# A change to a kernel

A Trainium2 kernel in raw Bass. Each change is traced through the code before it is run; then its result is given, and at the end why.

## The inputs

From the reference program:

~~~python
D_MODEL = 1024
BATCH = 1
SEQ = 512
DEPTH = 1
D_MIX = D_MODEL
D_MLSTM = D_MIX // 2
D_POOL = D_MIX - D_MLSTM
N_MLSTM_HEADS = 4
HEAD_DIM = D_MLSTM // N_MLSTM_HEADS
POOL_WINDOWS = (2, 4, 8, 16)
N_POOL_GROUPS = len(POOL_WINDOWS)
POOL_GROUP_DIM = D_POOL // N_POOL_GROUPS
N_DIRS = 2
N_GATE_COLS = N_DIRS * 2 * N_MLSTM_HEADS
D_IN_PROJ = 4 * D_MLSTM + N_GATE_COLS + D_POOL
D_FF = 4 * D_MODEL
CHUNK = 128
EPS = 1e-6
SSD_EXPAND = 2
D_INNER = SSD_EXPAND * D_MODEL
SSD_HEAD_DIM = 64
SSD_HEADS = D_INNER // SSD_HEAD_DIM
SSD_GROUPS = 4
SSD_HEADS_PER_GROUP = SSD_HEADS // SSD_GROUPS
SSD_STATE = 128
SSD_CONV = 4
SSD_CHUNK = 128
SSD_CONV_DIM = D_INNER + 2 * SSD_GROUPS * SSD_STATE
MLA_HEADS = 16
MLA_Q_LORA = 256
MLA_KV_LORA = 128
MLA_NOPE = 64
MLA_ROPE = 32
MLA_QK_DIM = MLA_NOPE + MLA_ROPE
MLA_V_DIM = 64
MLA_WIDTH = MLA_HEADS * MLA_V_DIM
ROPE_THETA = 10000.0
ATTN_Q_BLOCK = 128
D_FF_2 = 2816
FFN_CONV = 3
NORM_EPS = 1e-6
OFF_Z = D_INNER
def setup_inputs(seed=0):
    out = dict(first_inputs(seed))
    for name, value in second_inputs(seed + 1).items():
        if name != "x":
            out[name + "_2"] = value
    return out
def setup_inputs(seed=0):
    import zlib
    import numpy as np
    out = dict(_drawn_inputs(seed))
    spreads = {}
    factors = {'b_igate': 8.0,
     'g_head': 4.433,
     'norm_mix_g_2': 3.298,
     'conv_ssd_b_2': 4.123,
     'ssd_norm_g_2': 19.63,
     'q_a_norm_g_2': 8.0,
     'kv_a_norm_g_2': 8.0,
     'q_norm_g_2': 8.0,
     'k_norm_g_2': 8.0,
     'gate_b_2': 8.0,
     'norm_ffn_g_2': 11.54,
     'conv_ffn_b_2': 12.9,
     'd_skip_2': 42.096}
    for name, (base, spread) in spreads.items():
        noise = np.random.default_rng([zlib.crc32(name.encode()), seed]).standard_normal(out[name].shape)
        drawn = base * np.exp(spread * noise) if base else spread * noise
        out[name] = __import__('jax').numpy.asarray(drawn.astype(out[name].dtype))
    for name, factor in factors.items():
        out[name] = (out[name] * factor).astype(out[name].dtype)
    return out
~~~

## The kernel

This version passes the check below. Parts that the changes do not touch are left out, as marked.

~~~python
import numpy as np
import concourse.bass as bass
import concourse.mybir as mybir
P = 128
S = 512
D = 1024
KT = D // P
TOK = S // P
EPS = 1e-6
H1, DH = 4, 128
G1 = 36
WINDOWS = (2, 4, 8, 16)
SSD_H, SSD_P, SSD_G, XS_T, BC_T, TAPS = 32, 64, 4, 16, 8, 4
QH, QK, NOPE, ROPE, VD = 16, 96, 64, 32, 64
HU = 8
UP_T, TAPS_F = 22, 3
PAD = 8
SLAB = 16 * P
PHASES = [("q", 2), ("k", 2), ("v", 2), ("o", 2), ("u", 2), ("out", 4), ("ff1a", 8), ("ff2a", 8), ("ff1b", 8),
          ("ff2b", 8), ("misc", 2), ("xbc", 12), ("z", 8), ("gates", 8), ("ssd", 8), ("uq", 2), ("ukv", 2),
          ("mla", 4), ("wo", 4), ("upa", 16), ("downa", 8), ("upb", 6), ("downb", 4)]
WIDE = ("ff2a", "ff2b", "ssd", "downa")
OWN_BANKS = ("uq", "ukv")
SLAB0, SLABS, FREED, N_SLABS, _freed, _freed_wide = {}, {}, {}, 0, 0, 2
for _name, _n in PHASES:
    SLAB0[_name], SLABS[_name] = N_SLABS, _n
    N_SLABS += _n
    if _name in WIDE:
        FREED[_name], _freed_wide = _freed_wide, _freed_wide + _n
    elif _name not in OWN_BANKS:
        FREED[_name], _freed = _freed, _freed + 2 * _n
COLS, N_COLS = {}, 0
# ... lines 33 to 39 left out
def build(nc, x_d, slabs_d, ada_d, cols_d, gate_w_d, pool_w_d, consts_d, inv_d, rope_d, qkg_d, out_d):
    f32, f32r, bf16 = mybir.dt.float32, mybir.dt.float32r, mybir.dt.bfloat16
    ALU, ACT, AX = mybir.AluOpType, mybir.ActivationFunctionType, mybir.AxisListType
    base = (nc.sbuf_base + 31) // 32 * 32
    K = 1024
    def at(name, shape, dt, offset):
        return nc.alloc_sbuf_tensor_at(name, [P] + shape, dt, offset=base + offset)
# ... lines 47 to 51 left out
    h_hi, h_lo = h[:, 0:KT, :], h[:, KT:, :]
    A = 96 * K
    Z = A + 106 * K
    cols = at("cols", [N_COLS], f32, Z)
    consts = at("consts", [4, P], f32, Z + 1920)
    ident, keep_up, keep_low, causal = (consts[:, n, :] for n in range(4))
    mod = at("mod", [48], f32, Z + 3968)
    gain = at("gain", [16], f32, Z + 4160)
    small = at("small", [16], f32, Z + 4224)
    eps, c_act = small[:, 0:1], small[:, 8:16]
    mean = at("mean", [P], f32, Z + 4288)
    ones = at("ones", [P], f32, Z + 4800)
    kr_col = at("kr_col", [TOK, ROPE], f32, Z + 5312)
# ... lines 65 to 70 left out
    UW = S + 2 * PAD
# ... lines 72 to 98 left out
    xbc = at("xbc", [XS_T + BC_T, S], f32, A)
# ... lines 100 to 104 left out
    sm = at("sm", [1280], f32, A + 88 * K)
    p2 = at("p2", [2, 1280], f32, A + 93 * K)
    drow = at("drow", [4, S], f32, A + 88 * K)
    acum = at("acum", [S], f32, A + 103 * K)
    nac_col = at("nac_col", [TOK, SSD_H], f32, A + 105 * K)
    dt_col = at("dt_col", [TOK, SSD_H], f32, A + 105 * K + 512)
    rope = at("rope", [2, TOK, ROPE // 2], f32, A + 87 * K)
    qk_g = at("qk_g", [2, QK], f32, A + 104 * K)
    zt = at("zt", [2, S], f32, A + 88 * K)
    ys_hi = at("ys_hi", [XS_T, S], f32r, A + 56 * K)
    ys_lo = at("ys_lo", [XS_T, S], f32r, A)
    mix = at("mix", [8, S], f32, A + 32 * K)
    gm = at("gm", [8, S], f32, A + 88 * K)
    q2 = at("q2", [QH, S], f32, 64 * K)
    k2 = at("k2", [QH, S], f32, A)
# ... lines 120 to 123 left out
    tsq = at("tsq", [HU, QK], f32, A + 84 * K)
    trope = at("trope", [4, HU, ROPE // 2], f32, A + 54 * K)
    stat = at("stat", [3, HU], f32, A + 87 * K + 512)
    p3 = [at(f"p3_{n}", [1280], f32, A + (72, 48)[n] * K) for n in range(2)]
    pt = [at(f"pt_{n}", [1280], f32, A + (77, 82)[n] * K) for n in range(2)]
    mx = at("mx", [2, 3, TOK], f32, A + 87 * K + 640)
    mask16 = at("mask16", [2, P], bf16, A + 55 * K)
    att = at("att", [QH, S], f32r, 64 * K)
    ao = at("ao", [S], f32, A + 53 * K)
    mt = at("mt", [S], f32, A + 84 * K)
    mm_hi = at("mm_hi", [8, S], f32r, A)
    mm_lo = at("mm_lo", [8, S], f32r, A + 16 * K)
    sq_l = at("sq_l", [2, S], f32, A + 56 * K)
# ... lines 137 to 143 left out
    banks = [nc.alloc_psum_tensor(f"bank{n}", [P, S], f32) for n in range(8)]
    sems = {}
    def sem(name):
        if name not in sems:
            sems[name] = nc.alloc_semaphore(name)
        return sems[name]
    def col(name, n=0, first=0, rows=P):
        return cols[first:first + rows, bass.ds(COLS[name] + n, 1)]
    class Steps:
        def __init__(self, eng, name):
            self.eng, self.sem, self.n, self.turn, self.per = eng, sem(name), 0, 0, 0
        def __call__(self, ins):
            self.n += 1
            ins.then_inc(self.sem, 1)
            self.eng.wait_ge(self.sem, self.per * self.turn + self.n)
        def tell(self, ins, name, value):
            ins.then_inc(sem(name), 1)
            self.eng.wait_ge(sem(name), value)
        def loop(self, turn, per):
            self.turn, self.per, self.start = turn, per, self.n
        def end(self, turns):
            assert self.n - self.start == self.per, (self.n - self.start, self.per)
            self.n, self.turn, self.per = self.start + self.per * turns, 0, 0
    def spans(back):
        out, used = [], 0
        for j in range(TOK):
            lo, hi = (0, P * (j + 1)) if back else (P * j, S)
            out.append((j, lo, hi, used))
            used += hi - lo
        return out
    def beside():
        out, used = [], S
        for j in range(TOK - 1):
            lo = P * (j + 1)
            out.append((j, lo, S, used))
            used += S - lo
        return out
    block = nc.Block()
    with block:
        @block.sync
        def _(sp):
            sp.dma_start(cols[:], cols_d).then_inc(sem("cols_in"), 16)
            for k in range(0, KT, 4):
                sp.dma_start(x[:, k:k + 4, :], x_d[:, k:k + 4, :]).then_inc(sem("x_in"), 16)
            sp.dma_start(consts[:], consts_d).then_inc(sem("consts_in"), 16)
            sp.dma_start(gw[:], gate_w_d).then_inc(sem("gate_w_in"), 16)
            sp.dma_start(pool_w[:], pool_w_d).then_inc(sem("pool_w_in"), 16)
            for slot in range(2):
                sp.dma_start(raw[:, slot, :], slabs_d[slot, :, :]).then_inc(sem(f"raw_in{slot}"), 16)
            with sp.Fori(1, N_SLABS // 2) as i:
                for slot in range(2):
                    sp.wait_ge(sem("w_split"), 2 * i + slot - 1)
                    sp.dma_start(raw[:, slot, :], slabs_d[2 * i + slot, :, :]).then_inc(sem(f"raw_in{slot}"), 16)
            for m in range(KT):
# ... lines 198 to 201 left out
        def _(pool):
            def split(slot, nth):
                pool.tensor_tensor(w_hi[:, slot, :], raw[:, slot, :], ones[:, 0:1].to_broadcast([P, SLAB]),
                                   ALU.mult).then_inc(sem("w_head"), 1)
                pool.wait_ge(sem("w_head"), nth)
                pool.tensor_tensor(w_lo[:, slot, :], raw[:, slot, :], w_hi[:, slot, :].bitcast(f32),
                                   ALU.subtract).then_inc(sem("w_split"), 1)
# ... lines 209 to 215 left out
                    pool.wait_ge(sem("tile_done"), 4 * i + 2 * slot - 2)
                    pool.wait_ge(sem("w_split"), 2 * i + slot - 1)
                    split(slot, 2 * i + slot + 1)
        @block.scalar
        def _(act):
            do = Steps(act, "act_step")
            n_sq, n_root = 0, 0
            def fn(out, in_, f, **kw):
                return act.activation(out, in_, f, **kw)
            def tile_ready(name, t):
                act.wait_ge(sem("tile_done"), 2 * SLAB0[name] + t + 1)
            def free(ins, name, t):
                do.tell(ins, "bank_free", FREED[name] + t + 1)
            def squares(tiles, buf):
                nonlocal n_sq
                for tile in tiles:
                    if n_sq >= 2:
                        act.wait_ge(sem("sq_used"), n_sq - 1)
                    n_sq += 1
                    do.tell(fn(buf[:, (n_sq - 1) % 2, :], tile, ACT.Square), "sq_ready", n_sq)
            def root(buf, bank=7):
                nonlocal n_root
                act.wait_ge(sem("sq_used"), n_sq)
                if n_root:
                    act.wait_ge(sem("root_used"), n_root)
                n_root += 1
                do.tell(fn(buf[:], banks[bank][:], ACT.Sqrt, bias=eps), "root_ready", n_root)
            def norm():
                squares([x[:, k, :] for k in range(KT)], sq)
                root(rs)
            def heads(stage, shift=None):
                for k in range(KT):
                    n = KT * (stage - 1) + k + 1
                    act.wait_ge(sem("h_scaled"), n)
                    src = (t0, t1)[k % 2]
                    if shift is None:
                        do.tell(fn(h_hi[:, k, :], src[:], ACT.Copy), "h_head", n)
                    else:
                        do.tell(fn(h_hi[:, k, :], src[:], ACT.Identity, bias=mod[:, shift + k:shift + k + 1]), "h_head", n)
# ... lines 255 to 312 left out
                        act.wait_ge(sem("tile_done"), 4 * i + 2 * SLAB0[name] + t + 1)
# ... lines 314 to 332 left out
            with act.Fori(0, SLABS[name] // 2) as i:
                for t in range(4):
                    act.wait_ge(sem("tile_done"), 4 * i + 2 * SLAB0[name] + t + 1)
                    if t >= 2:
                        act.wait_ge(sem("conv_done"), 4 * i + t - 1)
# ... lines 338 to 342 left out
                    do.tell(fn(xbc[:, 4 * i + t, :], cacc[:, t % 2, :], ACT.Silu), "xbc_ready", 4 * i + t + 1)
            act.wait_ge(sem("dt_turned"), 1)
            for b, place in ((4, nac_col), (5, dt_col)):
                do(fn(place[:], banks[b][:, 0:P].rearrange("p (t g) -> p t g", t=TOK), ACT.Copy))
            do.tell(fn(kr_col[:], banks[6][:].rearrange("p (t g) -> p t g", t=TOK)[:, :, 64:64 + ROPE], ACT.Copy),
                    "dt_col_ready", 1)
            for hd in range(SSD_H):
                act.wait_ge(sem("diagonal_made"), hd + 1)
                e2 = p2[:, hd % 2, :]
                for j, lo, hi, used in beside():
                    do(fn(e2[:, used:used + hi - lo], banks[4 + hd % 2][:, lo:hi], ACT.Exp, bias=nac_col[:, j, hd:hd + 1]))
                do.tell(fn(e2[:, 0:S], e2[:, 0:S], ACT.Exp), "e2_made", hd + 1)
            act.wait_ge(sem("ys_made"), XS_T)
            name = "z"
            with act.Fori(0, SLABS[name] // 2) as i:
                for t in range(4):
                    act.wait_ge(sem("tile_done"), 4 * i + 2 * SLAB0[name] + t + 1)
                    if t >= 2:
                        act.wait_ge(sem("z_used"), 4 * i + t - 1)
                    else:
                        act.wait_ge(sem("z_used"), 4 * i)
                    do.tell(fn(zt[:, t % 2, :], banks[t % 2][:], ACT.Silu), "bank_free", 4 * i + FREED[name] + t + 1)
            act.wait_ge(sem("z_used"), XS_T)
            for g in range(SSD_G):
                squares([xbc[:, 4 * g + k, :] for k in range(4)], sq)
                root(rs)
            act.wait_ge(sem("root_used"), 8 + SSD_G)
            for t in range(16):
                tile_ready("gates", t)
# ... lines 372 to 380 left out
            def unit_in(n):
                keys, c, tok = n // 8, n // 4 % 2, n % 4
                if n % 2:
                    act.wait_ge(sem("tile_done"), 2 * (SLAB0["uq"] + n // 4) + n % 4 // 2 + 1)
                else:
                    act.wait_ge(sem("unit_done"), n // 2 + 1)
# ... lines 387 to 401 left out
            def unit_out(n):
                keys, c, tok = n // 8, n // 4 % 2, n % 4
                act.wait_ge(sem("heads_turned"), n + 1)
                for half in range(2):
                    h0 = 8 * c + 4 * half
                    ins = fn((k2 if keys else q2)[0:QK, h0:h0 + 4, P * tok:P * tok + P],
                             banks[4 + 2 * (n % 2) + half][0:QK, :].rearrange("p (h t) -> p h t", h=4), ACT.Copy)
                    if half:
                        do.tell(ins, "heads_ready", n + 1)
                    else:
                        do(ins)
# ... lines 413 to 449 left out
                            act.wait_ge(sem("tile_done"), 4 * i + 2 * SLAB0[name] + t + 1)
# ... lines 451 to 456 left out
        def _(dve):
            do = Steps(dve, "dve_step")
            n_root = 0
            n_x = 0
            def free(ins, name, t, which="bank_free"):
                do.tell(ins, which, FREED[name] + t + 1)
            def split(hi, lo, src):
                do(dve.tensor_copy(hi, src))
                return dve.tensor_tensor(lo, src, hi.bitcast(f32), ALU.subtract)
            def inverse_root(buf):
                nonlocal n_root
                n_root += 1
                dve.wait_ge(sem("root_ready"), n_root)
                do(dve.reciprocal(buf[:], buf[:]))
            def add_to_x(name, gate=None, wide=False):
                for m in range(KT):
                    s = SLAB0[name] + (m if wide else m // 2)
                    dve.wait_ge(sem("tile_done"), 2 * s + (2 if wide else m % 2 + 1))
                    bank = banks[(2 if wide else 0) + m % 2]
                    if gate is None:
                        ins = dve.tensor_tensor(x[:, m, :], bank[:], x[:, m, :], ALU.add)
                    else:
                        ins = dve.scalar_tensor_tensor(x[:, m, :], bank[:], mod[:, gate + m:gate + m + 1], x[:, m, :],
                                                       ALU.mult, ALU.add)
                    free(ins, name, m, "bank_free_wide" if wide else "bank_free")
            def told_x():
                nonlocal n_x
                n_x += 1
                do.tell(dve.tensor_copy(small[:, 2:3], small[:, 0:1]), "x_ready", n_x)
            def modulated(stage, scale, shift=None):
                inverse_root(rs)
                first = KT * (stage - 1)
                def scaled(k):
                    do.tell(dve.scalar_tensor_tensor((t0, t1)[k % 2][:], x[:, k, :], scale(k), rs[:], ALU.mult, ALU.mult),
                            "h_scaled", first + k + 1)
                scaled(0)
                for k in range(KT):
                    if k + 1 < KT:
                        scaled(k + 1)
                    dve.wait_ge(sem("h_head"), first + k + 1)
                    src, head = (t0, t1)[k % 2][:], h_hi[:, k, :].bitcast(f32)
                    if shift is None:
# ... lines 499 to 501 left out
                                                       ALU.add, ALU.subtract)
                    do.tell(ins, "h_ready", first + k + 1)
                do.tell(dve.tensor_copy(small[:, 2:3], small[:, 0:1]), "root_used", n_root)
            do(dve.memset(small[:], EPS))
            do(dve.memset(ones[:], 1.0))
            do.tell(dve.memset(mean[:], 1.0 / D), "set", 1)
            for n in range(2):
                do.tell(dve.memset(small[:, 3:4], 0.0), "bank_free_wide", n + 1)
            dve.wait_ge(sem("c_ready"), 1)
            for n in range(3 * KT):
                third, k = n // KT, n % KT
                dve.wait_ge(sem(f"ada_in{n % 6}"), 16 * (n // 6) + 16)
                acc = ada_acc[:, 2048 * third:2048 * third + 2048]
# ... lines 515 to 542 left out
            def scan(out, data0, data1, first, op0, op1, initial):
                rows_ = slice(first, first + H1)
                turn = slice(None, None, -1) if first else slice(None)
                do(dve.tensor_tensor_scan(out[rows_, turn], data0[rows_, turn], data1[rows_, turn], initial, op0, op1))
# ... lines 547 to 558 left out
            dve.wait_ge(sem("consts_in"), 16)
# ... lines 560 to 614 left out
                        dve.wait_ge(sem("bank_free"), 4 * i + FREED[up] + t + 1)
# ... lines 616 to 630 left out
            dve.wait_ge(sem("bank_free"), FREED["misc"] + 4)
# ... lines 632 to 647 left out
            with dve.Fori(0, SLABS["xbc"] // 2) as i:
                do.loop(i, 4 * (TAPS - 1))
                for t in range(4):
                    n = 4 * i + t
                    dve.wait_ge(sem("bank_free"), 4 * i + FREED["xbc"] + t + 1)
                    if t >= 2:
                        dve.wait_ge(sem("xbc_ready"), 4 * i + t - 1)
# ... lines 655 to 668 left out
                tok, quad = n // 4, n % 4
                dve.wait_ge(sem("xs_turned"), n + 1)
                scale = dt_col[:, tok, 8 * quad:8 * quad + 8].unsqueeze(2).to_broadcast([P, 8, SSD_P])
                do.tell(dve.tensor_tensor(xdt[:, tok, S * quad:S * quad + S].rearrange("p (h e) -> p h e", h=8),
                                          banks[n % 4][:].rearrange("p (h e) -> p h e", h=8), scale, ALU.mult),
                        "xdt_made", n + 1)
            def diagonal_exponents(hd):
                dve.wait_ge(sem("bc2_done"), hd + 1)
                if hd >= 2:
                    dve.wait_ge(sem("pv2_done"), hd - 1)
                for j in range(TOK):
                    part = slice(P * j, P * j + P)
                    ins = dve.tensor_scalar(p2[:, hd % 2, part], banks[4 + hd % 2][:, part], nac_col[:, j, hd:hd + 1], 0.0,
                                            ALU.add, ALU.min)
                    if j < TOK - 1:
                        do(ins)
                    else:
                        do.tell(ins, "diagonal_made", hd + 1)
            diagonal_exponents(0)
            for hd in range(SSD_H):
                g = hd // 8
                if hd % 8 == 0:
                    dve.wait_ge(sem("s2_done"), g + 1)
                    for j, lo, hi, used in beside():
                        do(dve.tensor_copy(sm[:, used:used + hi - lo], banks[j][:, lo:hi]))
                    for j in range(TOK):
                        part = slice(P * j, P * j + P)
                        ins = dve.tensor_tensor(sm[:, part], banks[j][:, part], keep_up, ALU.mult)
                        if j < TOK - 1:
                            do(ins)
                        else:
                            do.tell(ins, "sm_made", g + 1)
                if hd + 1 < SSD_H:
                    diagonal_exponents(hd + 1)
                dve.wait_ge(sem("e2_made"), hd + 1)
                do.tell(dve.tensor_tensor(p2[:, hd % 2, :], p2[:, hd % 2, :], sm[:], ALU.mult), "p2_made", hd + 1)
                if hd % 2:
                    pair = hd // 2
                    dve.wait_ge(sem("pv2_done"), hd + 1)
                    do.tell(dve.scalar_tensor_tensor(xbc[:, pair, :], xbc[:, pair, :], col("d_skip", pair),
                                                     banks[6 + pair % 2][:], ALU.mult, ALU.add), "ys_made", pair + 1)
            with dve.Fori(0, SLABS["z"] // 2) as i:
                for t in range(4):
                    dve.wait_ge(sem("bank_free"), 4 * i + FREED["z"] + t + 1)
                    place = xbc[:, 4 * i + t, :]
                    do.tell(dve.tensor_tensor(place, place, zt[:, t % 2, :], ALU.mult), "z_used", 4 * i + t + 1)
            do.tell(dve.memset(mean[:], 1.0 / (4 * P)), "mean_set", 3)
            for g in range(SSD_G):
                inverse_root(rs)
                for k in range(4 * g, 4 * g + 4):
                    do(dve.scalar_tensor_tensor(t1[:], xbc[:, k, :], col("ssd_g", k), rs[:], ALU.mult, ALU.mult))
                    ins = split(ys_hi[:, k, :], ys_lo[:, k, :], t1[:])
                    if k % 4 < 3:
                        do(ins)
                    else:
                        do.tell(ins, "root_used", n_root)
            dve.wait_ge(sem("bank_free"), FREED["gates"] + 16)
            for m in range(8):
                dve.wait_ge(sem("tile_done"), 2 * (SLAB0["ssd"] + m) + 2)
                do.tell(dve.tensor_tensor(mix[:, m, :], mix[:, m, :], banks[2 + m % 2][:], ALU.mult), "bank_free_wide",
                        FREED["ssd"] + m + 1)
# ... lines 730 to 749 left out
                cos, sin = (rope[:, s, tok, :].unsqueeze(1).to_broadcast([P, HU, ROPE // 2]) for s in range(2))
                first, second = tile[:, :, NOPE:NOPE + ROPE // 2], tile[:, :, NOPE + ROPE // 2:QK]
                for part, src, f in ((0, first, cos), (1, second, sin), (2, first, sin), (3, second, cos)):
                    do(dve.tensor_tensor(trope[:, part, :, :], src, f, ALU.mult))
                do(dve.tensor_tensor(first, trope[:, 0, :, :], trope[:, 1, :, :], ALU.subtract))
                do.tell(dve.tensor_tensor(second, trope[:, 2, :, :], trope[:, 3, :, :], ALU.add), "heads_scaled", n + 1)
            do(dve.tensor_copy(mask16[:, 0, :], ident))
            do.tell(dve.tensor_copy(mask16[:, 1, :], causal), "mask_made", 1)
            def maxima(hd):
                for i, lo, hi, used in spans(1):
                    dve.wait_ge(sem("s3_done"), TOK * hd + i + 1)
                    top, bias = (mx[:, hd % 2, n, i:i + 1] for n in range(2))
                    do(dve.tensor_reduce(top, banks[i][:, 0:hi], AX.X, ALU.max))
                    do.tell(dve.tensor_scalar(bias, top, -QK ** -0.5, None, ALU.mult), "max_made", TOK * hd + i + 1)
            maxima(0)
            for step in range(QH + 2):
# ... lines 766 to 774 left out
                if step >= 2 and step % 2:
                    pair = step // 2 - 1
                    dve.wait_ge(sem("pv3_done"), 2 * pair + 2)
                    do(dve.tensor_copy(ao[:], banks[7][:]))
                    do.tell(split(att[:, 2 * pair, :], att[:, 2 * pair + 1, :], ao[:]), "att_made", pair + 1)
            for m in range(8):
                dve.wait_ge(sem("tile_done"), 2 * SLAB0["mla"] + m + 1)
                free(dve.tensor_tensor(mt[:], gm[:, m, :], banks[m % 2][:], ALU.mult), "mla", m)
                do(dve.tensor_tensor(mix[:, m, :], mix[:, m, :], mt[:], ALU.add))
# ... lines 784 to 794 left out
                            dve.wait_ge(sem("bank_free"), 4 * i + FREED[up] + 2 * slot + m + 1)
# ... lines 796 to 816 left out
                dve.wait_ge(sem("tile_done"), 2 * SLAB0["downb"] + m + 1)
# ... lines 818 to 820 left out
        def _(pe):
            n_sq = 0
            def three(out, w, a, start, stop):
                pe.matmul(out, w[0], a[0], start=start, stop=False)
                pe.matmul(out, w[0], a[1], start=False, stop=False)
                return pe.matmul(out, w[1], a[0], start=False, stop=stop)
            def weights(slot, tile, n=1):
                part = slice(P * tile, P * (tile + n))
                return w_hi[:, slot, part], w_lo[:, slot, part]
            def product(name, hi, lo, kt=KT, gate=None):
                wide = name in WIDE
                bank0, which = (2, "bank_free_wide") if wide else (0, "bank_free")
                def turn(i):
                    for slot in range(2):
                        pe.wait_ge(sem("w_split"), 2 * i + SLAB0[name] + slot + 1)
                        for m in range(1 if wide else 2):
                            t = slot if wide else 2 * slot + m
                            per = 2 if wide else 4
                            before = FREED[name] + t - 1
                            if not isinstance(i, int) or before > 0:
                                pe.wait_ge(sem(which), per * i + before)
                            for k in range(kt):
                                last = three(banks[bank0 + t % 2][:], weights(slot, (16 if wide else KT) * m + k),
                                             (hi[:, k, :], lo[:, k, :]), k == 0, k == kt - 1)
                            last.then_inc(sem("tile_done"), 2 if wide else 1)
                if SLABS[name] == 2:
                    turn(0)
                else:
                    with pe.Fori(0, SLABS[name] // 2) as i:
                        turn(i)
            def sum_squares(n, buf, bank=7):
                nonlocal n_sq
                for k in range(n):
                    pe.wait_ge(sem("sq_ready"), n_sq + 1)
                    pe.matmul(banks[bank][:], mean[:], buf[:, n_sq % 2, :], start=k == 0, stop=k == n - 1)\
                      .then_inc(sem("sq_used"), 1)
                    n_sq += 1
            def norm(stage):
                sum_squares(KT, sq)
                pe.wait_ge(sem("h_ready"), KT * stage)
            def row(n, count):
                return ident[0:count, n:n + 1].to_broadcast([count, P])
# ... lines 863 to 876 left out
                pe.wait_ge(sem("w_split"), SLAB0["v"] + c + 1)
                for m in range(2):
                    pe.wait_ge(sem("bank_free"), FREED["v"] + 2 * c + m - 1)
# ... lines 880 to 884 left out
                    last.then_inc(sem("tile_done"), 1)
            product("o", h_hi, h_lo)
            product("u", h_hi, h_lo)
            pe.wait_ge(sem("consts_in"), 16)
# ... lines 889 to 892 left out
            pe.wait_ge(sem("bank_free"), FREED["u"] + 4)
# ... lines 894 to 939 left out
            for t in range(TOK):
# ... lines 941 to 943 left out
                last = pe.transpose(banks[6][:, P * t:P * t + P], mz[:, tok], ident)
            last.then_inc(sem("dt_turned"), 1)
            pe.wait_ge(sem("xbc_ready"), XS_T + BC_T)
            for n in range(TOK * 4):
                tok, quad = n // 4, n % 4
                if n >= 4:
                    pe.wait_ge(sem("xdt_made"), n - 3)
                for m in range(4):
                    last = pe.transpose(banks[n % 4][:, P * m:P * m + P], xbc[:, 4 * quad + m, P * tok:P * tok + P], ident)
                last.then_inc(sem("xs_turned"), 1)
            pe.wait_ge(sem("xdt_made"), TOK * 4)
            def running_sums(hd):
                if hd >= 2:
                    pe.wait_ge(sem("e2_made"), hd - 1)
                pe.matmul(banks[4 + hd % 2][:], row(hd, 32), acum[0:32, :], start=True, stop=True).then_inc(sem("bc2_done"), 1)
            running_sums(0)
            for hd in range(SSD_H):
                g, pair = hd // 8, hd // 2
                if hd % 8 == 0:
                    if g:
                        pe.wait_ge(sem("sm_made"), g)
                    for j, lo, hi, used in spans(0):
                        last = pe.matmul(banks[j][:, lo:hi], xbc[:, XS_T + g, P * j:P * j + P], xbc[:, XS_T + SSD_G + g, lo:hi],
                                         start=True, stop=True)
                    last.then_inc(sem("s2_done"), 1)
                if hd + 1 < SSD_H:
                    running_sums(hd + 1)
                pe.wait_ge(sem("p2_made"), hd + 1)
                if hd % 2 == 0 and pair >= 2:
                    pe.wait_ge(sem("ys_made"), pair - 1)
                out = banks[6 + pair % 2][64 * (hd % 2):64 * (hd % 2) + 64, :]
                blocks = [(j, P * j, P * j + P, P * j) for j in range(TOK)] + beside()
                for nth, (j, lo, hi, used) in enumerate(blocks):
                    last = pe.matmul(out[:, lo:hi], xdt[:, j, SSD_P * hd:SSD_P * hd + SSD_P], p2[:, hd % 2, used:used + hi - lo],
                                     start=nth == 0, stop=nth == len(blocks) - 1)
                last.then_inc(sem("pv2_done"), 1)
            product("z", h_hi, h_lo)
            pe.wait_ge(sem("mean_set"), 3)
            for g in range(SSD_G):
                sum_squares(4, sq)
            product("gates", h_hi, h_lo)
            pe.wait_ge(sem("root_used"), 8 + SSD_G)
            product("ssd", ys_hi, ys_lo, 16)
            pe.wait_ge(sem("mean_set"), 4)
            sum_squares(2, sq_l)
            pe.wait_ge(sem("mean_set"), 5)
            sum_squares(1, sq_l)
            pe.wait_ge(sem("qn_made"), 3)
            pe.wait_ge(sem("bank_free"), FREED["gates"] + 16)
            def unit(n):
                keys, tok, slot = n // 8, slice(P * (n % 4), P * (n % 4) + P), n // 4 % 2
                pe.wait_ge(sem("w_split"), SLAB0["uq"] + n // 4 + 1)
                if n >= 2:
                    pe.wait_ge(sem("unit_squared"), n - 1)
                width = S if keys else 4 * QK
                for half in range(2):
                    for k in range(1 if keys else 2):
                        first = (0 if keys else 2 * width * k) + width * half
                        kk = 2 if keys else k
                        last = three(banks[2 * (n % 2) + half][:, 0:width], (qn_hi[:, kk, tok], qn_lo[:, kk, tok]),
                                     (w_hi[:, slot, first:first + width], w_lo[:, slot, first:first + width]),
                                     k == 0, bool(keys) or k == 1)
                last.then_inc(sem("tile_done" if n % 2 else "unit_done"), 1)
            def turn_heads(n):
                pe.wait_ge(sem("heads_scaled"), n + 1)
                if n >= 2:
                    pe.wait_ge(sem("heads_ready"), n - 1)
                for hh in range(HU):
                    last = pe.transpose(banks[4 + 2 * (n % 2) + hh // 4][0:QK, P * (hh % 4):P * (hh % 4) + P],
                                        tt[:, n % 2, hh, :], ident)
                last.then_inc(sem("heads_turned"), 1)
            for n in range(16):
                unit(n)
# ... lines 1017 to 1019 left out
            pe.wait_ge(sem("heads_ready"), 16)
            def scores(hd):
                for i, lo, hi, used in spans(1):
                    if hd:
                        pe.wait_ge(sem("p3_made"), TOK * (hd - 1) + i + 1)
                    pe.matmul(banks[i][:, 0:hi], q2[0:QK, hd, P * i:P * i + P], k2[0:QK, hd, 0:hi], start=True, stop=False)
                    pe.matmul(banks[i][:, P * i:hi], mask16[:, 0, :], mask16[:, 1, :], start=False, stop=True)\
                      .then_inc(sem("s3_done"), 1)
            def turn_probabilities(hd):
                if hd:
                    pe.wait_ge(sem("pt_made"), hd)
                for i, lo, hi, used in spans(1):
                    pe.wait_ge(sem("p3_scaled"), TOK * hd + i + 1)
                    for j in range(i + 1):
                        bank, first = ((4, 0), (5, 0), (6, 0), (5, 384))[j]
                        last = pe.transpose(banks[bank][:, first + P * (i - j):first + P * (i - j) + P],
                                            p3[hd % 2][:, used + P * j:used + P * j + P], ident)
                last.then_inc(sem("p3_turned"), 1)
            def weighted_values(hd):
                pair = hd // 2
                pe.wait_ge(sem("pt_made"), hd + 1)
                if hd % 2 == 0 and pair:
                    pe.wait_ge(sem("att_made"), pair)
                out = banks[7][64 * (hd % 2):64 * (hd % 2) + 64, :]
                for j, lo, hi, used in spans(0):
                    last = pe.matmul(out[:, lo:hi], v2[:, j, VD * hd:VD * hd + VD], pt[hd % 2][:, used:used + hi - lo],
                                     start=j == 0, stop=j == TOK - 1)
                last.then_inc(sem("pv3_done"), 1)
            pe.wait_ge(sem("mask_made"), 1)
            for step in range(QH + 2):
                if step < QH:
# ... lines 1051 to 1067 left out
def kernel(**inputs):
# ... lines 1069 to 1072 left out
    def pairs(w):
        n = w.shape[1] // 256
        kt = w.shape[0] // P
        out = np.zeros((n, P, 2, KT, P), w.dtype)
        out[:, :, :, :kt] = w.reshape(kt, P, n, 2, P).transpose(2, 1, 3, 0, 4)
        return out.reshape(n, P, SLAB)
    def wides(w):
        return w.reshape(16, P, KT, P).transpose(2, 1, 0, 3).reshape(KT, P, SLAB)
    def tiles(a):
        return a.reshape(-1, P).T
# ... lines 1083 to 1114 left out
    def rows32(a):
        out = np.zeros((P, 1), a.dtype)
        out[0:32, 0] = a
        return out
# ... lines 1119 to 1125 left out
               "d_skip": tiles(np.repeat(one["d_skip_2"], SSD_P)), "ssd_g": tiles(one["ssd_norm_g_2"]),
# ... lines 1127 to 1131 left out
    at = np.arange(P)
# ... lines 1133 to 1146 left out
    drams = [nc.dram_tensor(name, a.shape, mybir.dt.from_np(a.dtype), kind="ExternalInput").ap() for name, a in arrays.items()]
    out = nc.dram_tensor("out", (P, KT, S), mybir.dt.float32, kind="ExternalOutput").ap()
# ... lines 1149 to 1152 left out
~~~

## The check

Each version is built for the chip and then run in the instruction-level simulator with its race detector on. The run must end, and the outputs must be finite and agree with the reference within bounds. A version can fail by a data race, a semaphore race, a deadlock, NaN or inf, wrong values, a read of memory that it has not written, or a refusal by the build. The simulator fills memory that was never written with NaN and refuses most reads of bytes that still belong to an earlier tile. The race detector takes semaphore waits and drains, with what follows from them, as order. Queue order serves between TensorE's matmuls and transposes, except in the row-tile case below; on another engine it does not order a compute instruction's write after an earlier compute instruction's read, whatever the distance. It also counts as data races, when nothing orders them, two engines on one PSUM bank and 32-partition quadrant, reads included; two matmuls from different row tiles of one tiling mode into one bank and quadrant; and two Pool instructions in which different Q7 cores both read or both write the same 16 partitions, the cores being counted from each operand's start partition. A wait on an engine's compute instruction covers its earlier compute instructions. Most reads of SBUF or PSUM bytes last written under another tensor's name are refused, padding included.

## Change 1, to the kernel above

~~~diff
--- before.py
+++ after.py
@@ -55,6 +55,9 @@
     cols = at("cols", [N_COLS], f32, Z)
     consts = at("consts", [4, P], f32, Z + 1920)
     ident, keep_up, keep_low, causal = (consts[:, n, :] for n in range(4))
+    mask16 = at("mask16", [2, P], bf16, Z + 1920 + 3 * 4 * P)
+    mask16_made = at("mask16_made", [2, P], bf16, A + 103 * K)
+    ident16, causal16 = mask16[:, 0, :], mask16[:, 1, :]
     mod = at("mod", [48], f32, Z + 3968)
     gain = at("gain", [16], f32, Z + 4160)
     small = at("small", [16], f32, Z + 4224)
@@ -110,7 +113,7 @@
     dt_col = at("dt_col", [TOK, SSD_H], f32, A + 105 * K + 512)
     rope = at("rope", [2, TOK, ROPE // 2], f32, A + 87 * K)
     qk_g = at("qk_g", [2, QK], f32, A + 104 * K)
-    zt = at("zt", [2, S], f32, A + 88 * K)
+    zt = at("zt", [S], f32, A + 54 * K)
     ys_hi = at("ys_hi", [XS_T, S], f32r, A + 56 * K)
     ys_lo = at("ys_lo", [XS_T, S], f32r, A)
     mix = at("mix", [8, S], f32, A + 32 * K)
@@ -127,7 +130,6 @@
     p3 = [at(f"p3_{n}", [1280], f32, A + (72, 48)[n] * K) for n in range(2)]
     pt = [at(f"pt_{n}", [1280], f32, A + (77, 82)[n] * K) for n in range(2)]
     mx = at("mx", [2, 3, TOK], f32, A + 87 * K + 640)
-    mask16 = at("mask16", [2, P], bf16, A + 55 * K)
     att = at("att", [QH, S], f32r, 64 * K)
     ao = at("ao", [S], f32, A + 53 * K)
     mt = at("mt", [S], f32, A + 84 * K)
@@ -171,13 +173,21 @@
             out.append((j, lo, hi, used))
             used += hi - lo
         return out
-    def beside():
-        out, used = [], S
-        for j in range(TOK - 1):
-            lo = P * (j + 1)
-            out.append((j, lo, S, used))
-            used += S - lo
+    def paired(back):
+        out, used = [], 0
+        for j in (1, 0, 2, 3) if back else (0, 1, 3, 2):
+            lo, hi = (0, P * (j + 1)) if back else (P * j, S)
+            out.append((j, lo, hi, used))
+            used += hi - lo
         return out
+    def diagonals(a, back):
+        first, wide = (P, a[:, 2 * P:]) if back else (7 * P, a[:, 0:8 * P])
+        wide = wide.rearrange("p (r c) -> p r c", r=2)
+        near = a[:, first:first + 2 * P].rearrange("p (r c) -> p r c", r=2)
+        far = wide[:, :, 3 * P:] if back else wide[:, :, 0:P]
+        return far, near
+    def score_place(j):
+        return ((1, 0), (2, 0), (3, 0), (3, 256))[j]
     block = nc.Block()
     with block:
         @block.sync
@@ -346,22 +356,23 @@
                 do(fn(place[:], banks[b][:, 0:P].rearrange("p (t g) -> p t g", t=TOK), ACT.Copy))
             do.tell(fn(kr_col[:], banks[6][:].rearrange("p (t g) -> p t g", t=TOK)[:, :, 64:64 + ROPE], ACT.Copy),
                     "dt_col_ready", 1)
+            def half_tanh(pair):
+                act.wait_ge(sem("tile_done"), 2 * SLAB0["z"] + pair + 1)
+                if pair:
+                    act.wait_ge(sem("z_used"), pair)
+                do.tell(fn(zt[:], banks[0][:], ACT.Tanh, scale=0.5), "z_tanh", pair + 1)
             for hd in range(SSD_H):
                 act.wait_ge(sem("diagonal_made"), hd + 1)
                 e2 = p2[:, hd % 2, :]
-                for j, lo, hi, used in beside():
-                    do(fn(e2[:, used:used + hi - lo], banks[4 + hd % 2][:, lo:hi], ACT.Exp, bias=nac_col[:, j, hd:hd + 1]))
-                do.tell(fn(e2[:, 0:S], e2[:, 0:S], ACT.Exp), "e2_made", hd + 1)
-            act.wait_ge(sem("ys_made"), XS_T)
-            name = "z"
-            with act.Fori(0, SLABS[name] // 2) as i:
-                for t in range(4):
-                    act.wait_ge(sem("tile_done"), 4 * i + 2 * SLAB0[name] + t + 1)
-                    if t >= 2:
-                        act.wait_ge(sem("z_used"), 4 * i + t - 1)
-                    else:
-                        act.wait_ge(sem("z_used"), 4 * i)
-                    do.tell(fn(zt[:, t % 2, :], banks[t % 2][:], ACT.Silu), "bank_free", 4 * i + FREED[name] + t + 1)
+                for j, lo, hi, used in paired(0):
+                    if j < TOK - 1:
+                        do(fn(e2[:, used + P:used + hi - lo], banks[4 + hd % 2][:, lo + P:hi], ACT.Exp, bias=nac_col[:, j, hd:hd + 1]))
+                two, two_more = diagonals(e2, 0)
+                do(fn(two, two, ACT.Exp))
+                do.tell(fn(two_more, two_more, ACT.Exp), "e2_made", hd + 1)
+                if hd % 2 == 0 and hd:
+                    half_tanh(hd // 2 - 1)
+            half_tanh(XS_T - 1)
             act.wait_ge(sem("z_used"), XS_T)
             for g in range(SSD_G):
                 squares([xbc[:, 4 * g + k, :] for k in range(4)], sq)
@@ -505,6 +516,10 @@
             do(dve.memset(small[:], EPS))
             do(dve.memset(ones[:], 1.0))
             do.tell(dve.memset(mean[:], 1.0 / D), "set", 1)
+            dve.wait_ge(sem("consts_in"), 16)
+            do(dve.tensor_copy(mask16_made[:, 0, :], ident))
+            do(dve.tensor_copy(mask16_made[:, 1, :], causal))
+            do.tell(dve.tensor_copy(mask16[:], mask16_made[:]), "mask_made", 1)
             for n in range(2):
                 do.tell(dve.memset(small[:, 3:4], 0.0), "bank_free_wide", n + 1)
             dve.wait_ge(sem("c_ready"), 1)
@@ -672,15 +687,22 @@
                 do.tell(dve.tensor_tensor(xdt[:, tok, S * quad:S * quad + S].rearrange("p (h e) -> p h e", h=8),
                                           banks[n % 4][:].rearrange("p (h e) -> p h e", h=8), scale, ALU.mult),
                         "xdt_made", n + 1)
+            def gated_pair(pair):
+                y = xbc[:, pair, :]
+                dve.wait_ge(sem("pv2_done"), 2 * pair + 2)
+                do.tell(dve.scalar_tensor_tensor(y, y, col("d_skip", pair), banks[6 + pair % 2][:], ALU.mult, ALU.add),
+                        "ys_made", pair + 1)
+                dve.wait_ge(sem("z_tanh"), pair + 1)
+                free(dve.scalar_tensor_tensor(zt[:], zt[:], 1.0, banks[0][:], ALU.add, ALU.mult), "z", pair)
+                do.tell(dve.scalar_tensor_tensor(y, zt[:], 0.5, y, ALU.mult, ALU.mult), "z_used", pair + 1)
             def diagonal_exponents(hd):
                 dve.wait_ge(sem("bc2_done"), hd + 1)
                 if hd >= 2:
                     dve.wait_ge(sem("pv2_done"), hd - 1)
-                for j in range(TOK):
-                    part = slice(P * j, P * j + P)
-                    ins = dve.tensor_scalar(p2[:, hd % 2, part], banks[4 + hd % 2][:, part], nac_col[:, j, hd:hd + 1], 0.0,
-                                            ALU.add, ALU.min)
-                    if j < TOK - 1:
+                for nth, (j, lo, hi, used) in enumerate(paired(0)):
+                    ins = dve.tensor_scalar(p2[:, hd % 2, used:used + P], banks[4 + hd % 2][:, lo:lo + P], nac_col[:, j, hd:hd + 1],
+                                            0.0, ALU.add, ALU.min)
+                    if nth < TOK - 1:
                         do(ins)
                     else:
                         do.tell(ins, "diagonal_made", hd + 1)
@@ -689,29 +711,20 @@
                 g = hd // 8
                 if hd % 8 == 0:
                     dve.wait_ge(sem("s2_done"), g + 1)
-                    for j, lo, hi, used in beside():
-                        do(dve.tensor_copy(sm[:, used:used + hi - lo], banks[j][:, lo:hi]))
-                    for j in range(TOK):
-                        part = slice(P * j, P * j + P)
-                        ins = dve.tensor_tensor(sm[:, part], banks[j][:, part], keep_up, ALU.mult)
-                        if j < TOK - 1:
-                            do(ins)
-                        else:
-                            do.tell(ins, "sm_made", g + 1)
+                    for j, lo, hi, used in paired(0):
+                        bank, first = score_place(j)
+                        do(dve.tensor_copy(sm[:, used:used + hi - lo], banks[bank][:, first:first + hi - lo]))
+                    two, two_more = diagonals(sm, 0)
+                    keep = keep_up.unsqueeze(1).to_broadcast([P, 2, P])
+                    do(dve.tensor_tensor(two, two, keep, ALU.mult))
+                    do.tell(dve.tensor_tensor(two_more, two_more, keep, ALU.mult), "sm_made", g + 1)
+                dve.wait_ge(sem("e2_made"), hd + 1)
+                do.tell(dve.tensor_tensor(p2[:, hd % 2, :], p2[:, hd % 2, :], sm[:], ALU.mult), "p2_made", hd + 1)
+                if hd % 2 == 0 and hd:
+                    gated_pair(hd // 2 - 1)
                 if hd + 1 < SSD_H:
                     diagonal_exponents(hd + 1)
-                dve.wait_ge(sem("e2_made"), hd + 1)
-                do.tell(dve.tensor_tensor(p2[:, hd % 2, :], p2[:, hd % 2, :], sm[:], ALU.mult), "p2_made", hd + 1)
-                if hd % 2:
-                    pair = hd // 2
-                    dve.wait_ge(sem("pv2_done"), hd + 1)
-                    do.tell(dve.scalar_tensor_tensor(xbc[:, pair, :], xbc[:, pair, :], col("d_skip", pair),
-                                                     banks[6 + pair % 2][:], ALU.mult, ALU.add), "ys_made", pair + 1)
-            with dve.Fori(0, SLABS["z"] // 2) as i:
-                for t in range(4):
-                    dve.wait_ge(sem("bank_free"), 4 * i + FREED["z"] + t + 1)
-                    place = xbc[:, 4 * i + t, :]
-                    do.tell(dve.tensor_tensor(place, place, zt[:, t % 2, :], ALU.mult), "z_used", 4 * i + t + 1)
+            gated_pair(XS_T - 1)
             do.tell(dve.memset(mean[:], 1.0 / (4 * P)), "mean_set", 3)
             for g in range(SSD_G):
                 inverse_root(rs)
@@ -753,8 +766,6 @@
                     do(dve.tensor_tensor(trope[:, part, :, :], src, f, ALU.mult))
                 do(dve.tensor_tensor(first, trope[:, 0, :, :], trope[:, 1, :, :], ALU.subtract))
                 do.tell(dve.tensor_tensor(second, trope[:, 2, :, :], trope[:, 3, :, :], ALU.add), "heads_scaled", n + 1)
-            do(dve.tensor_copy(mask16[:, 0, :], ident))
-            do.tell(dve.tensor_copy(mask16[:, 1, :], causal), "mask_made", 1)
             def maxima(hd):
                 for i, lo, hi, used in spans(1):
                     dve.wait_ge(sem("s3_done"), TOK * hd + i + 1)
@@ -953,34 +964,48 @@
                 last.then_inc(sem("xs_turned"), 1)
             pe.wait_ge(sem("xdt_made"), TOK * 4)
             def running_sums(hd):
+                bank = banks[4 + hd % 2]
                 if hd >= 2:
                     pe.wait_ge(sem("e2_made"), hd - 1)
-                pe.matmul(banks[4 + hd % 2][:], row(hd, 32), acum[0:32, :], start=True, stop=True).then_inc(sem("bc2_done"), 1)
+                pe.matmul(bank[:], row(hd, 32), acum[0:32, :], start=True, stop=True).then_inc(sem("bc2_done"), 1)
+            def group_scores(g):
+                if g:
+                    pe.wait_ge(sem("sm_made"), g)
+                for j, lo, hi, used in spans(0):
+                    bank, first = score_place(j)
+                    last = pe.matmul(banks[bank][:, first:first + hi - lo], xbc[:, XS_T + g, P * j:P * j + P],
+                                     xbc[:, XS_T + SSD_G + g, lo:hi], start=True, stop=True)
+                last.then_inc(sem("s2_done"), 1)
+            def z_tile(pair):
+                slab, m = SLAB0["z"] + pair // 2, pair % 2
+                pe.wait_ge(sem("w_split"), slab + 1)
+                if pair:
+                    pe.wait_ge(sem("bank_free"), FREED["z"] + pair)
+                for k in range(KT):
+                    last = three(banks[0][:], weights(slab % 2, KT * m + k), (h_hi[:, k, :], h_lo[:, k, :]), k == 0, k == KT - 1)
+                last.then_inc(sem("tile_done"), 1)
+            group_scores(0)
             running_sums(0)
             for hd in range(SSD_H):
-                g, pair = hd // 8, hd // 2
-                if hd % 8 == 0:
-                    if g:
-                        pe.wait_ge(sem("sm_made"), g)
-                    for j, lo, hi, used in spans(0):
-                        last = pe.matmul(banks[j][:, lo:hi], xbc[:, XS_T + g, P * j:P * j + P], xbc[:, XS_T + SSD_G + g, lo:hi],
-                                         start=True, stop=True)
-                    last.then_inc(sem("s2_done"), 1)
+                pair = hd // 2
                 if hd + 1 < SSD_H:
                     running_sums(hd + 1)
+                if hd % 2:
+                    z_tile(pair)
+                    if hd % 8 == 7 and hd + 1 < SSD_H:
+                        group_scores(hd // 8 + 1)
                 pe.wait_ge(sem("p2_made"), hd + 1)
                 if hd % 2 == 0 and pair >= 2:
                     pe.wait_ge(sem("ys_made"), pair - 1)
                 out = banks[6 + pair % 2][64 * (hd % 2):64 * (hd % 2) + 64, :]
-                blocks = [(j, P * j, P * j + P, P * j) for j in range(TOK)] + beside()
-                for nth, (j, lo, hi, used) in enumerate(blocks):
+                for nth, (j, lo, hi, used) in enumerate(paired(0)):
                     last = pe.matmul(out[:, lo:hi], xdt[:, j, SSD_P * hd:SSD_P * hd + SSD_P], p2[:, hd % 2, used:used + hi - lo],
-                                     start=nth == 0, stop=nth == len(blocks) - 1)
+                                     start=nth == 0, stop=nth == TOK - 1)
                 last.then_inc(sem("pv2_done"), 1)
-            product("z", h_hi, h_lo)
             pe.wait_ge(sem("mean_set"), 3)
             for g in range(SSD_G):
                 sum_squares(4, sq)
+            pe.wait_ge(sem("bank_free"), FREED["gates"])
             product("gates", h_hi, h_lo)
             pe.wait_ge(sem("root_used"), 8 + SSD_G)
             product("ssd", ys_hi, ys_lo, 16)
@@ -1023,7 +1048,7 @@
                     if hd:
                         pe.wait_ge(sem("p3_made"), TOK * (hd - 1) + i + 1)
                     pe.matmul(banks[i][:, 0:hi], q2[0:QK, hd, P * i:P * i + P], k2[0:QK, hd, 0:hi], start=True, stop=False)
-                    pe.matmul(banks[i][:, P * i:hi], mask16[:, 0, :], mask16[:, 1, :], start=False, stop=True)\
+                    pe.matmul(banks[i][:, P * i:hi], ident16, causal16, start=False, stop=True)\
                       .then_inc(sem("s3_done"), 1)
             def turn_probabilities(hd):
                 if hd:
~~~

### Trace

1. Hunks in order.
- `mask16` (bf16, [2, P]) moves to Z + 1920 + 1536, over `causal`; new `mask16_made` at A + 103K; views `ident16`, `causal16`.
- `zt` becomes [S] at A + 54K.
- Old `mask16` at A + 55K removed.
- `beside` replaced by `paired`, `diagonals`, `score_place`.
- ScalarE: `half_tanh` (bank 0, `tile_done`, `z_used`, new `z_tanh`); new Exp layout; z loop and the `ys_made` wait removed.
- VectorE start: masks built early, `mask_made`.
- VectorE: `gated_pair` (banks 0, 6, 7; `bank_free`, `z_used`, `ys_made`); `sm` from banks 1 to 3; `diagonal_exponents(hd + 1)` moved after `p2_made`; z loop removed.
- Late mask copies removed.
- TensorE: `group_scores`, `z_tile` into bank 0, `paired` blocks, `product("z")` removed, a `bank_free` wait before "gates".
- `scores` uses the new views.

2. Masks. `consts` is 4 × 512 bytes; `causal` starts at byte 1536. `mask16` is 2 × 128 × 2 = 512 bytes, exactly `causal`, ending at Z + 3968 = `mod`. The copies follow `dve.wait_ge(sem("consts_in"), 16)`, and each `do` waits for completion, so `causal` is read before it is overwritten. `mask16` is written whole under its own name before `pe.wait_ge(sem("mask_made"), 1)`. No printed line reads `causal` afterwards; the first-layer code is left out. `mask16_made` shares bytes with `acum`, used far later. All operands are SBUF; bf16 into SBUF is legal.

3. Layout. `paired(0)` gives (0, 0, 512, 0), (1, 128, 512, 512), (3, 384, 512, 896), (2, 256, 512, 1024), total 1280. Diagonals sit at 0, 512, 896, 1024. `diagonals(a, 0)`: `far` is columns 0:128 and 512:640, `near` is 896:1152. These match. ScalarE off-diagonals: 128:512, 640:896, 1152:1280; all 1280 columns are written. `score_place`: j=2 fills bank 3 columns 0:256, j=3 columns 256:384. Both have `start=True, stop=True`; the Trainium skill, PSUM — Partial Sum Buffer, states that a start clears bits and not data, so j=2's values stay. The pv matmuls start with j=0, which covers 0:512, and the rest accumulate. silu(z) = 0.5·z·(1 + tanh(z/2)), which `gated_pair` computes. The arithmetic holds.

4. `zt` at A + 54K to A + 56K: `xbc` ends at 48K, `ys_hi` starts at 56K. ScalarE writes `zt` whole before any read. The place of `xdt` is left out, so its overlap cannot be judged.

5. Deadlock? PE hd=0: scores, `running_sums(0)`, `(1)`, waits `p2_made` 1. DVE: diagonal 0, `sm`, waits `e2_made` 1, which ACT gives; `p2_made` 1; diagonal 1. PE hd=1: `running_sums(2)` (`e2_made` 1), `z_tile(0)`, pv 1. DVE hd=1: `p2_made` 2, diagonal 2 (`bc2_done` 3, `pv2_done` 1). ACT hd=2: `e2_made` 3, `half_tanh(0)`. DVE hd=2: `p2_made` 3, `gated_pair(0)` (`pv2_done` 2, `z_tanh` 1), diagonal 3. PE hd=2: `running_sums(3)` needs `e2_made` 2, pv 2. PE hd=3: `running_sums(4)`, `z_tile(1)` needs `bank_free` FREED["z"] + 1, given in `gated_pair(0)`. hd=7: `group_scores(1)` needs `sm_made` 1, long given. Last: `z_tile(15)` at hd=31 follows `gated_pair(14)` at DVE hd=30; `half_tanh(15)`, `gated_pair(15)` finish. `w_split` for slab z+2 needs two `tile_done` of slab z, given by `z_tile(0)`, `(1)`. No cycle appears.

6. Counts. `tile_done` rises 16 times from 2·SLAB0["z"], two per slab, as before; ACT waits 2·SLAB0["z"] + pair + 1. `bank_free` rises 16 times to FREED["z"] + 16 = FREED["gates"], `z_used` and `ys_made` 16 each. The constants agree.

7. `bank_free` changes hands from ScalarE (xbc phase) to VectorE. `gated_pair(0)` follows `z_tanh` 1, told by ScalarE after all its xbc increments. ScalarE's "gates" increments follow `tile_ready`, behind PE's new wait for FREED["gates"]. One engine increments at a time; no wait is ambiguous.

8. Bank 0. `z_tile(0)` has no `bank_free` wait; the last readers are the xdt multiplies, closed by `pe.wait_ge(sem("xdt_made"), TOK * 4)`. ScalarE reads, then VectorE reads after `z_tanh`; PE's next write waits for VectorE's `free`. ScalarE's read of pair+1 follows `tile_done`. `zt` rewrite: `act.wait_ge(sem("z_used"), pair)`. "gates" tile 0 waits only FREED − 1 in `product`, and the added wait covers the last read. Ordered throughout.

9. Banks 1 to 3 and `sm`. `group_scores(g)` waits `sm_made` g, after the copies. `sm` is rewritten at hd = 8g after `do.tell(... "p2_made")` completed the last read. Slot weights: Pool rewrites a slot after `tile_done` of both its tiles. Nothing open.

10. Banks 4 and 5. VectorE reads bank 4 + hd % 2 before `diagonal_made`; ScalarE reads after it. `running_sums(hd + 2)` waits `e2_made` hd + 1. `diagonal_exponents(hd + 2)` waits `bc2_done` hd + 3. The `p2` slot rewrite waits `pv2_done` hd − 1, the readers of head hd − 2. These waits are unchanged and still suffice.

11. Banks 6 and 7. `gated_pair(p)` now runs at DVE hd = 2p + 2 and reads bank 6 + p % 2 after `pv2_done` 2p + 2. PE meanwhile writes head 2p + 2, pair p + 1, the other bank. Head 2p + 4 reuses the bank and waits `ys_made` pair − 1 = p + 1. For p=0: head 4 waits `ys_made` 1, which DVE gave at hd=2. Closed by that line.

12. Removed waits. `act.wait_ge(sem("ys_made"), XS_T)` guarded the old `zt` over `sm`; `zt` has left those bytes. `squares` of `xbc` still follow `z_used` 16. `sum_squares` writes bank 7 after `mean_set` 3, told after `gated_pair(15)` read bank 7. `xbc[:, pair]` is overwritten after the transposes, through `xs_turned`. `do` counts are self-consistent, as the additions lie outside any `do.loop`.

13. Operands. Each new `scalar_tensor_tensor` has at most one PSUM input, which the Trainium skill, PSUM — Partial Sum Buffer, sets as the limit. All start at partition 0. The in-place strided Exp and multiply have identical input and output patterns; later dims step 512 elements within the row. Tanh with an immediate scale is a plain activation. With early `consts_in` waiting, `set` is told first and the DMA needs nothing from VectorE.

14. Values. Off-diagonal exponents are the same expressions. For very negative z, 1 + tanh loses relative precision, but the absolute error is near 1e-7·|z|.

15. Weighing. No printed line shows a fault. The riskiest new access is bank 0 shared by three engines, closed by `z_tanh`, `bank_free` FREED["z"] + pair and `tile_done`. The remaining risk is `zt` or `causal` against omitted buffers and lines. The forecast is a pass.

Verdict before the run: it passes the check (chance of passing: 77 in 100).

### Result

The version passed the check.

## Why change 1 passed

A near version failed with a data race:

~~~text
PsumBankConflict: PSUM bank conflict (core 0): Activation READ(bank4) and the earlier DVE READ(bank4) both use PSUM bank 4, partitions 0-31, and nothing orders them: the earlier instruction is DVE instruction #521 and engine Activation is only synchronized with DVE instructions through #520.
[cut]
~~~

From that version to this one:

~~~diff
--- before.py
+++ after.py
@@ -363,12 +363,9 @@
                 do.tell(fn(zt[:], banks[0][:], ACT.Tanh, scale=0.5), "z_tanh", pair + 1)
             for hd in range(SSD_H):
-                act.wait_ge(sem("bc2_done"), hd + 1)
-                if hd >= 2:
-                    act.wait_ge(sem("pv2_done"), hd - 1)
+                act.wait_ge(sem("diagonal_made"), hd + 1)
                 e2 = p2[:, hd % 2, :]
                 for j, lo, hi, used in paired(0):
                     if j < TOK - 1:
                         do(fn(e2[:, used + P:used + hi - lo], banks[4 + hd % 2][:, lo + P:hi], ACT.Exp, bias=nac_col[:, j, hd:hd + 1]))
-                act.wait_ge(sem("diagonal_made"), hd + 1)
                 two, two_more = diagonals(e2, 0)
                 do(fn(two, two, ACT.Exp))
~~~

The most fragile place is the pair of running-sum banks, `banks[4 + hd % 2]`, which two engines read for every head: VectorE in `diagonal_exponents` and ScalarE in the off-diagonal `Exp`. The rule comes from the check and from the Trainium skill, PSUM — Partial Sum Buffer: two engines on one bank and 32-partition quadrant collide, read against read included, even on disjoint columns. The message agrees with it.

The line that keeps this right is `act.wait_ge(sem("diagonal_made"), hd + 1)` at the top of ScalarE's head loop. VectorE tells `diagonal_made` on the last of its four bank reads, so ScalarE reads only after all four. The same wait carries `bc2_done` and `pv2_done`, which `diagonal_exponents` has already waited on.

The near version waited only on `bc2_done` and `pv2_done` at the top and moved the `diagonal_made` wait below the three off-diagonal `Exp` reads. Both engines were then released by the same `bc2_done` increment. That matches the message: an Activation read and a DVE read of bank 4, partitions 0-31, with ScalarE ordered only through DVE #520 and not #521. Instruction #521 is likely the first `tensor_scalar` of `diagonal_exponents(0)`, as bank 4 serves even heads. The pass is a simulator result; the chip was not run.

The trace in hindsight. Step 10 decided it: "VectorE reads bank 4 + hd % 2 before `diagonal_made`; ScalarE reads after it", the order that the near version lost. Steps 8 and 11 closed banks 0, 6 and 7. Steps 2 and 4 rested on left-out lines: later readers of `causal`, and the place of `xdt` against `zt`. Step 5 used a partly printed Pool loop for `w_split`, and step 7 relied on the omitted increments of the xbc and "gates" phases. The pass settles these doubts for the simulator, along with the tanh precision of step 14. Step 15 ranked bank 0 as riskiest; the near failure lay in bank 4.

To carry over. When a loop is rearranged in which ScalarE and VectorE read different columns of one PSUM bank, check that one engine's first read waits on the other's last read. A shared wait on the matmul that filled the bank does not order the two readers.
